# A change to a kernel

A Trainium2 kernel in raw Bass. Each change is traced through the code before it is run; then its result is given, and at the end why.

## The inputs

From the reference program:

~~~python
D_MODEL = 1024
BATCH = 1
SEQ = 1024
DEPTH = 2
DEC_BATCH = 1
DEC_SEQ = 32
PAST_LEN = 128
CHUNK = 64
N_MIXERS = 2
N_LAYERS_A = (DEPTH + 1) // 2
N_LAYERS_B = DEPTH // 2
A_HEADS = 16
A_HEAD_DIM = D_MODEL // A_HEADS
A_KV_HEADS = 4
A_GROUP = A_HEADS // A_KV_HEADS
IDX_HEADS = 8
IDX_DIM = 64
TOPK_MAX = 256
A_QBLOCK = CHUNK
A_Q_COLS = A_HEADS * A_HEAD_DIM
A_KV_COLS = A_KV_HEADS * A_HEAD_DIM
IDX_Q_COLS = IDX_HEADS * IDX_DIM
A_SPLITS = (A_Q_COLS, A_Q_COLS + A_KV_COLS, A_Q_COLS + 2 * A_KV_COLS,
            A_Q_COLS + 2 * A_KV_COLS + IDX_Q_COLS, A_Q_COLS + 2 * A_KV_COLS + IDX_Q_COLS + IDX_DIM)
A_IN_COLS = A_SPLITS[-1] + IDX_HEADS
IDX_SCALE = IDX_DIM ** -0.5 * IDX_HEADS ** -0.5
B_HEADS = 8
B_HEAD_DIM = D_MODEL // (2 * B_HEADS)
B_QBLOCK = 128
B_IN_COLS = 3 * B_HEADS * 2 * B_HEAD_DIM
D_FF = -(-8 * D_MODEL // (3 * 256)) * 256
PLE_DIM = 256
ALPHA = (2 * DEPTH) ** 0.25
BETA = (8 * DEPTH) ** -0.25
LN_EPS = 1e-5
_drawn_inputs = setup_inputs
def setup_inputs(seed: int = 0) -> dict:
    key = jax.random.key(seed)
    ks = jax.random.split(key, 24)
    n = jax.random.normal
    f32 = jnp.float32
    return {
        'x_prompt': n(ks[0], (BATCH, SEQ, D_MODEL), f32),
        'x_sample': n(ks[1], (DEC_BATCH, DEC_SEQ, D_MODEL), f32),
        'cache_a_k': n(ks[2], (N_LAYERS_A, DEC_BATCH, PAST_LEN, A_KV_HEADS, A_HEAD_DIM), f32),
        'cache_a_v': n(ks[3], (N_LAYERS_A, DEC_BATCH, PAST_LEN, A_KV_HEADS, A_HEAD_DIM), f32),
        'cache_a_kidx': n(ks[4], (N_LAYERS_A, DEC_BATCH, PAST_LEN, IDX_DIM), f32),
        'cache_b_k': n(ks[5], (N_LAYERS_B, DEC_BATCH, PAST_LEN, B_HEADS, 2 * B_HEAD_DIM), f32),
        'cache_b_v': n(ks[6], (N_LAYERS_B, DEC_BATCH, PAST_LEN, B_HEADS, 2 * B_HEAD_DIM), f32),
        'p_prompt': n(ks[7], (DEPTH, BATCH, SEQ, PLE_DIM), f32),
        'p_sample': n(ks[8], (DEPTH, DEC_BATCH, DEC_SEQ, PLE_DIM), f32),
        'a_w_in': n(ks[9], (N_LAYERS_A, D_MODEL, A_IN_COLS), f32) * D_MODEL ** -0.5,
        'a_w_out': n(ks[10], (N_LAYERS_A, A_Q_COLS, D_MODEL), f32) * (A_Q_COLS ** -0.5 * BETA),
        'b_w_in': n(ks[11], (N_LAYERS_B, D_MODEL, B_IN_COLS), f32) * D_MODEL ** -0.5,
        'b_lambda': n(ks[12], (N_LAYERS_B, 4, B_HEAD_DIM), f32) * 0.1,
        'b_subln': 1.0 + 0.02 * n(ks[13], (N_LAYERS_B, 2 * B_HEAD_DIM), f32),
        'b_w_out': n(ks[14], (N_LAYERS_B, 2 * B_HEADS * B_HEAD_DIM, D_MODEL), f32) * ((2 * B_HEADS * B_HEAD_DIM) ** -0.5 * BETA),
        'ffn_w13': n(ks[15], (DEPTH, D_MODEL, 2 * D_FF), f32) * D_MODEL ** -0.5,
        'ffn_w2': n(ks[16], (DEPTH, D_FF, D_MODEL), f32) * (D_FF ** -0.5 * BETA),
        'ple_w_proj': n(ks[17], (DEPTH, PLE_DIM, D_MODEL), f32) * (PLE_DIM ** -0.5 * BETA),
        'ple_w_gate': n(ks[18], (DEPTH, D_MODEL, D_MODEL), f32) * D_MODEL ** -0.5,
        'ln_gain': 1.0 + 0.02 * n(ks[19], (DEPTH, 2, D_MODEL), f32),
        'ln_bias': 0.02 * n(ks[20], (DEPTH, 2, D_MODEL), f32),
    }
def setup_inputs(seed=0):
    import zlib
    import numpy as np
    out = dict(_drawn_inputs(seed))
    spreads = {}
    factors = {}
    for name, (base, spread) in spreads.items():
        noise = np.random.default_rng([zlib.crc32(name.encode()), seed]).standard_normal(out[name].shape)
        drawn = base * np.exp(spread * noise) if base else spread * noise
        out[name] = __import__('jax').numpy.asarray(drawn.astype(out[name].dtype))
    for name, factor in factors.items():
        out[name] = (out[name] * factor).astype(out[name].dtype)
    return out
~~~

## The kernel

This version passes the check below. Parts that the changes do not touch are left out, as marked.

~~~python
import math
from contextlib import ExitStack
import concourse.bass as bass
from concourse import mybir
ALU = mybir.AluOpType
ACT = mybir.ActivationFunctionType
F32 = mybir.dt.float32
F32R = mybir.dt.float32r
P = 128
D = 1024
KC = D // P
SEQ, NEW, PAST = 1024, 32, 128
TOK = SEQ + NEW
PIECES = 3
TP = TOK // PIECES
QT = SEQ // P
SAMPLE = QT
CHUNK = 64
# ... lines 19 to 21 left out
BH = 8
# ... lines 23 to 28 left out
BIG = 1.0e30
BARRED = -3.0e38
TAKEN = -3.3e38
TAKEN_BELOW = -3.2e38
LOWEST = -3.4e38
IDX_SCALE = IDXD ** -0.5 * IDXH ** -0.5
LAMBDA_INIT = 0.8 - 0.6 * math.exp(-0.3)
A_IN = 2120
QI0, KI0 = 1536, 2048
KEYCOLS = TOK + PAST
VBLK = QT + 2
VNEW, VCACHE = QT, QT + 1
def keys_of(tile):
    return P * (tile + 1) if tile < QT else PAST + NEW
def bias_at(tile):
    return P * tile * (tile + 1) // 2
def logit_parts(tile):
    if tile == SAMPLE:
        return [(0, P, TOK), (P, NEW, SEQ)]
    L = keys_of(tile)
    return [(a, max(256, min(512, L - a)), a) for a in range(0, L, 512)]
def first_query(tile):
    return P * tile if tile < QT else TOK - P
class Core:
    pass
# ... lines 54 to 60 stand in the diff
        plan[name] = (tuple(base), slots)
        for s in range(4):
            base[s] += passes * slots.count(s)
    return plan
PLAN = ring_plan()
def turn(phase, i, u):
    base, slots = PLAN[phase]
    s = slots[u]
    return s, i * slots.count(s) + (base[s] + slots[:u].count(s))
def load_unit(c, sp, phase, i, u, parts, kc):
    s, n = turn(phase, i, u)
    sp.wait_ge(c.split[s], 2 * n + 2)
    for dst, src in parts:
        sp.dma_start(dst(c.w_raw[s][:, 0:kc]), src).then_inc(c.loaded[s], 32 // len(parts))
def whole(t):
    return t
def split_unit(c, pool, phase, i, u, kc):
    s, n = turn(phase, i, u)
    pool.wait_ge(c.loaded[s], 32 * n + 32)
    pool.wait_ge(c.used[s], n + 1)
    nc = c.nc
    zero = c.zeros[:, :].rearrange("p (a b) -> p a b", a=1).to_broadcast([P, kc, P])
    nc.gpsimd.tensor_tensor(c.w_hi[s][:, 0:kc], c.w_raw[s][:, 0:kc], zero, ALU.add).then_inc(c.split[s], 1)
    pool.wait_ge(c.split[s], 2 * n + 3)
    nc.gpsimd.tensor_tensor(c.w_lo[s][:, 0:kc], c.w_raw[s][:, 0:kc], c.w_hi[s][:, 0:kc].bitcast(F32),
                            ALU.subtract).then_inc(c.split[s], 1)
def unit_ready(c, pe, phase, i, u):
    s, n = turn(phase, i, u)
    pe.wait_ge(c.split[s], 2 * n + 4)
    return s
def piece_done(c, mm, t, sem, s):
    mm.then_inc(sem, 1) if t < PIECES - 1 else mm.then_inc(c.used[s], 1)
def await_piece(c, eng, phase, i, u, t, sem, before):
    if t < PIECES - 1:
        eng.wait_ge(sem, 2 * before + t + 1)
    else:
        s, n = turn(phase, i, u)
        eng.wait_ge(c.used[s], n + 2)
def product(c, out, terms):
    last, n = None, 0
    for (wh, wl), (xh, xl) in terms:
        for w, x in ((wh, xh), (wh, xl), (wl, xh)):
            last = c.nc.tensor.matmul(out, w, x, start=(n == 0), stop=(n == 3 * len(terms) - 1))
            n += 1
    return last
def unit_product(c, out, s, kc, xh, xl, t, cols=P):
    return product(c, out, [((c.w_hi[s][:, k, 0:cols], c.w_lo[s][:, k, 0:cols]),
                             (xh[:, k, piece(t)], xl[:, k, piece(t)])) for k in range(kc)])
def piece(t):
    return slice(TP * t, TP * t + TP)
def bank(c, b, n=512):
    return c.psum[:, 512 * b:512 * b + n]
def load_x(c):
# ... lines 114 to 119 left out
    s_nat = [c.sem("x_loaded0"), c.sem("x_loaded1")]
    s_tail, s_par = c.sem("x_sample_loaded"), c.sem("params_loaded")
    s_t, s_hi, s_lo = c.sem("x_transposed"), c.sem("x_hi_done"), c.sem("x_lo_done")
    s_c, s_l = c.sem("const_steps"), c.sem("lambda_steps")
    x = c.dram["x_prompt"].rearrange("b (t p) d -> (b t) p d", p=P)
    def sync(sp):
        sp.dma_start(nat[:, 0], x[0]).then_inc(s_nat[0], 16)
        sp.dma_start(nat[:, 1], x[1]).then_inc(s_nat[1], 16)
        sp.dma_start(par[0:32, :], c.dram["ln_gain"].rearrange("l w (k p) -> (l w k) p", p=P)).then_inc(s_par, 16)
        sp.dma_start(par[32:64, :], c.dram["ln_bias"].rearrange("l w (k p) -> (l w k) p", p=P)).then_inc(s_par, 16)
        sp.dma_start(par[64:65, :], c.dram["b_subln"]).then_inc(s_par, 16)
        sp.dma_start(par[65:66, :], c.dram["b_subln"]).then_inc(s_par, 16)
        sp.dma_start(lam[:, :], c.dram["b_lambda"].rearrange("l a d -> l (a d)").to_broadcast([P, 256])).then_inc(s_par, 16)
# ... lines 133 to 137 left out
        sp.dma_start(nat[0:NEW, 0], c.dram["x_sample"].rearrange("b t d -> (b t) d")).then_inc(s_tail, 16)
    def pool(g):
        nc.gpsimd.memset(c.zeros[:, :], 0.0).then_inc(s_c, 1)
        nc.gpsimd.memset(c.ident[:, :], 0.0).then_inc(s_c, 1)
        nc.gpsimd.memset(c.mean_d[:, :], 1.0 / D).then_inc(s_c, 1)
# ... lines 143 to 145 left out
        nc.gpsimd.affine_select(out=c.ident[:, :], in_=c.ident[:, :], compare_op=ALU.not_equal, fill=1.0,
                                base=0, pattern=[[-1, P]], channel_multiplier=1).then_inc(s_c, 1)
        nc.gpsimd.iota(c.dist[:, :], pattern=[[-1, SEQ]], base=SEQ - P, channel_multiplier=1,
                       allow_small_or_imprecise_dtypes=True).then_inc(s_c, 1)
        for s in range(4):
            g.sem_inc(c.split[s], 2)
    def tensor(pe):
# ... lines 153 to 156 left out
        with pe.Fori(0, 4) as i:
            for j in (0, 1):
                pe.wait_ge(s_nat[j], 16 * i + 16)
                for b in (0, 1):
                    pe.wait_ge(s_lo, 4 * i + 2 * j + b + 1)
                    for k in range(4):
                        mm = nc.tensor.transpose(bank(c, 2 * j + b)[:, P * k:P * k + P],
# ... lines 164 to 166 left out
        for k in range(KC):
            mm = nc.tensor.transpose(bank(c, 4)[:, NEW * k:NEW * k + NEW], nat[0:NEW, 0, P * k:P * k + P],
# ... lines 169 to 175 left out
    def scalar(act):
        with act.Fori(0, 4) as i:
            for j in (0, 1):
                for bk, (ks, ts), b in places(i, j):
                    act.wait_ge(s_t, 4 * i + 2 * j + b + 5)
                    nc.scalar.activation(c.x_hi[:, ks, ts], bank(c, bk).rearrange("p (k t) -> p k t", k=4),
                                         ACT.Copy).then_inc(s_hi, 1)
        act.wait_ge(s_t, 21)
        nc.scalar.activation(c.x_hi[:, :, SEQ:TOK], bank(c, 4, KC * NEW).rearrange("p (k t) -> p k t", k=KC),
                             ACT.Copy).then_inc(s_hi, 1)
        act.wait_ge(s_l, 2)
        nc.scalar.activation(lsum[:, 2:4], lsum[:, 0:2], ACT.Exp).then_inc(s_l, 1)
# ... lines 188 to 221 left out
def index_projection(c):
    nc = c.nc
    base = c.bias_bytes
# ... lines 225 to 233 left out
    s_p, s_hi, s_lo = c.sem("idx_pieces"), c.sem("idx_hi_done"), c.sem("idx_lo_done")
# ... lines 235 to 237 left out
    def sync(sp):
        for u in range(4):
            load_unit(c, sp, "index", 0, u, [(whole, w[:, :, QI0 + P * u:QI0 + P * u + P])], KC)
        load_unit(c, sp, "index", 0, 4, [(lambda t: t[:, :, 0:72], w[:, :, KI0:KI0 + 72])], KC)
        sp.wait_ge(c.phase_over, 3)
        sp.dma_start(cache[:, :], c.dram["cache_a_kidx"][0, 0]).then_inc(s_ca, 16)
        sp.wait_ge(s_nat, 2)
        sp.dma_start(c.dram["new_a_kidx_prompt"][0, 0].rearrange("(t p) d -> p t d", p=P),
                     kw_nat[:, 0:QT, 0:IDXD]).then_inc(s_out, 16)
        sp.dma_start(c.dram["new_a_kidx_sample"][0, 0], kw_nat[P - NEW:P, QT, 0:IDXD]).then_inc(s_out, 16)
    def pool(g):
        for u in range(5):
            split_unit(c, g, "index", 0, u, KC)
# ... lines 251 to 315 left out
        at = P * (QT - 1 - t) if t < QT else (SEQ - P) - 32
        return c.dist[:, at:at + n]
    def tensor(pe):
        for n, (t, h) in enumerate(work):
            L, q, ch, m = keys_of(t), first_query(t), h // 2, h % 2
            if n >= 4:
                pe.wait_ge(s_relu, n - 3)
            rows = slice(64 * m, 64 * m + 64)
            parts = logit_parts(t)
            for at, w, key in parts:
                o = c.psum[:, 1024 * (n % 4) + at:1024 * (n % 4) + at + w]
                last = product(c, o, [((c.qi[0][rows, ch, q:q + P], c.qi[1][rows, ch, q:q + P]),
                                       (c.ki[0][rows, key:key + w], c.ki[1][rows, key:key + w]))])
            last.then_inc(s_dot, 1)
    def scalar(act):
        for n, (t, h) in enumerate(work):
            L = keys_of(t)
            act.wait_ge(s_dot, n + 1)
            if n >= 2:
                act.wait_ge(s_acc, n - 1)
            nc.scalar.activation(relu[n % 2][:, 0:L], c.psum[:, 1024 * (n % 4):1024 * (n % 4) + L],
                                 ACT.Relu).then_inc(s_relu, 1)
# ... lines 338 to 346 left out
        step = 4
# ... lines 348 to 381 left out
def attention(c, kind):
    nc = c.nc
    A = kind == "A"
# ... lines 385 to 388 left out
    no = c.phase_no
    at = c.bias_bytes if A else 0
    def place(nm, shape, dt, size=None):
        nonlocal at
        t = c.at(nm + kind, shape, dt, at)
        n = 4
        for x in shape[1:]:
            n *= x
        at += -(-n // 32) * 32
        return t
    q_hi, q_lo = place("q_hi", [P, TOK], F32R), place("q_lo", [P, TOK], F32R)
    k_hi, k_lo = place("k_hi", [P, KEYCOLS], F32R), place("k_lo", [P, KEYCOLS], F32R)
# ... lines 401 to 403 left out
    pt = place("pt", [P, slots, 512 // wide, 2, wide], F32R)
    kc_nat = place("k_cache", [P, P], F32)
# ... lines 406 to 408 left out
        dist = place("dist", [P, SEQ + PAST + NEW], F32)
    stat = place("stat", [P, 3, 10], F32)
    p_at = at
    prob = place("prob", [P, 3, 2, SEQ], F32)
    v_col = c.at("v_col" + kind, [P, TOK], F32, p_at)
    k_col = v_col if A else c.at("k_colB", [P, TOK], F32, p_at + 8192)
    k_nat = c.at("k_nat" + kind, [P, 9, P], F32, p_at + 16384)
    assert c.base + at <= c.end, (c.base + at, c.end)
    S = lambda n: c.sem(n + kind)
    s_piece, s_phi, s_plo = S("pieces"), S("pieces_hi"), S("pieces_lo")
    s_nt, s_nhi, s_nlo = S("rows_transposed"), S("rows_hi"), S("rows_done")
    s_cache, s_out = S("cache_loaded"), S("rows_stored")
    s_s, s_t, s_nb, s_exp, s_norm = S("logits"), S("logits_read"), S("row_max"), S("exp_done"), S("probs_ready")
    s_small, s_cleared = S("small_steps"), S("max_cleared")
    s_pt, s_pthi, s_ptlo = S("probs_transposed"), S("probsT_hi"), S("probsT_lo")
    s_o, s_oe = S("outputs"), S("outputs_read")
    s_dist, s_iota = S("dist_scaled"), S("dist_counted")
# ... lines 426 to 429 left out
    def groups(t):
        b = blocks(t)
        return [b[j:j + per] for j in range(0, len(b), per)]
    first_group, g = [], 0
    for _, t in steps:
# ... lines 435 to 438 left out
    def columns(a, at):
        return a[0, 0].rearrange("s h d -> s (h d)")[:, bass.ds(at, wd)]
# ... lines 441 to 446 left out
        def weights(start, width, at):
            return w[:, :, start:][:, :, bass.ds(at, width)]
# ... lines 449 to 460 left out
    def pool(g):
        if not A:
            g.wait_ge(c.phase_over, 3 * no)
            nc.gpsimd.iota(dist[:, 0:SEQ], pattern=[[-1, SEQ]], base=SEQ - P, channel_multiplier=1,
                           allow_small_or_imprecise_dtypes=True).then_inc(s_iota, 1)
            nc.gpsimd.iota(dist[:, SEQ:], pattern=[[-1, PAST + NEW]], base=NEW, channel_multiplier=1,
                           allow_small_or_imprecise_dtypes=True).then_inc(s_iota, 1)
        with g.Fori(0, passes) as i:
            for u in range(3):
                split_unit(c, g, name, i, u, KC)
    def tensor(pe):
        def unit(i, u, pieces=range(PIECES)):
            s = unit_ready(c, pe, name, i, u)
            for t in pieces:
                o = bank(c, unit_banks[u][t], TP)
                last = unit_product(c, o, s, KC, c.x_hi, c.x_lo, t)
                piece_done(c, last, t, s_piece, s)
        def row_group(i, n, src, tiles, extra=None):
# ... lines 479 to 579 left out
        def exps(i, s, maps):
            g2, t = steps[s]
            L = keys_of(t)
            act.wait_ge(s_nb, i * N + s + 1)
            for m in maps:
                sigma = 2.0 ** (-(2 * g2 + m + 1) / 2) if A else 1.0
                nc.scalar.activation(prob[:, s % 3, m, 0:L], prob[:, s % 3, m, 0:L], ACT.Exp,
                                     bias=stat[:, s % 3, 2 + m:3 + m], scale=sigma,
                                     accum_out=stat[:, s % 3, 4 + m:5 + m]).then_inc(s_exp, 1)
# ... lines 589 to 677 left out
    def vector(v):
# ... lines 679 to 684 left out
        def read_logits(i, s, m):
            g2, t = steps[s]
            L, sl = keys_of(t), s % 3
# ... lines 688 to 704 left out
        def normalise(i, s):
            g2, t = steps[s]
            L, sl = keys_of(t), s % 3
# ... lines 708 to 710 left out
            p0, p1 = prob[:, sl, 0, 0:L], prob[:, sl, 1, 0:L]
# ... lines 712 to 721 left out
        def transposed(i, s, some):
            t = steps[s][1]
            for j, gr in list(enumerate(groups(t)))[some]:
                n = first_group[s] + j
                v.wait_ge(s_pthi, 2 * (i * GROUPS + n + 1))
                sl, b = n % slots, bank(c, turn_banks[n % 3]).rearrange("p (x w) -> p x w", w=wide)
# ... lines 728 to 735 left out
        def take_output(i, s):
# ... lines 737 to 756 left out
        if not A:
            v.wait_ge(s_iota, 2)
            nc.vector.scalar_tensor_tensor(out=dist[:, :], in0=dist[:, :], scalar=-1.0, in1=dist[:, :],
                                           op0=ALU.mult, op1=ALU.max).then_inc(s_dist, 1)
            v.wait_ge(s_dist, 1)
            nc.vector.memset(dist[0:64, SEQ - CHUNK:SEQ], BIG).then_inc(s_dist, 1)
            v.wait_ge(s_dist, 2)
            nc.vector.tensor_scalar(dist[:, :], dist[:, :], 0.5, None, ALU.mult).then_inc(s_dist, 1)
            v.wait_ge(s_dist, 3)
        with v.Fori(0, passes) as i:
            def rows_of(n):
                b = bank(c, 4 + n % 2)
                if n == 0:
                    v.wait_ge(s_nhi, HI_ROWS * i + 1)
                    nc.vector.tensor_tensor(v_lo[:, VCACHE, :], vc_nat[:, :], v_hi[:, VCACHE, :].bitcast(F32),
                                            ALU.subtract).then_inc(s_nlo, 1)
                r = n % 3
                rows = k_nat if A or n >= 3 else v_nat
# ... lines 775 to 792 left out
                if r < 2:
                    nc.vector.tensor_copy(rows[:, 4 * r:4 * r + 4, :], b.rearrange("p (t d) -> p t d", t=4)).then_inc(s_nlo, 1)
                else:
                    nc.vector.tensor_copy(rows[0:NEW, QT, :], b[0:NEW, 0:P]).then_inc(s_nlo, 1)
            def k_piece(t):
                v.wait_ge(s_phi, 9 * i + (0 if A else 3) + t + 1)
                if A:
                    b = unit_banks[0][t]
                    src = c.psum[0:64, 512 * b:512 * b + TP]
# ... lines 802 to 822 left out
                rows_of(4)
                q_piece(i, 8, 2, 2, 0)
                rows_of(5)
            for s in range(N + 3):
                if A and s == QT + 1:
                    for t in range(PIECES):
                        q_piece(i, 6 + t, t, 2, 1)
                if s >= 3:
                    take_output(i, s - 3)
                if s < N:
                    read_logits(i, s, 0)
                if 2 <= s < N + 2:
                    transposed(i, s - 2, slice(0, 2))
                if s < N:
                    read_logits(i, s, 1)
                if 2 <= s < N + 2:
                    transposed(i, s - 2, slice(2, 3))
                if 1 <= s <= N:
                    normalise(i, s - 1)
                if 2 <= s < N + 2:
                    transposed(i, s - 2, slice(3, None))
            if A:
                nc.vector.tensor_scalar(c.bias[:, :], c.bias[:, :], 0.25, None, ALU.mult).then_inc(s_dist, 1)
                v.wait_ge(s_dist, i + 1)
            else:
# ... lines 848 to 853 stand in the diff
    o_hi = c.at("o_hi" + kind, [P, KC, TOK], F32R, 0)
    o_lo = c.at("o_lo" + kind, [P, KC, TOK], F32R, 33792)
    if kind == "B":
        sq = c.at("o_sq", [P, PIECES, KC, TP], F32, 33792)
        root = c.at("o_root", [P, PIECES, TP], F32, 67584)
        pick = c.at("o_pick", [P, 2 * BH - 1], F32, 67584 + 4 * TOK)
    S = lambda n: c.sem(n + kind)
    s_hi, s_lo, s_p, s_y = S("o_hi_done"), S("o_lo_done"), S("out_pieces"), S("out_added")
    if kind == "B":
        s_sq, s_ms, s_sd, s_rs = S("o_squares"), S("o_mean_sq"), S("o_rooted"), S("o_scaled")
        s_pick, s_rec, s_bc = S("o_picker"), S("o_reciprocal"), S("o_spread")
    w = (c.dram["a_w_out"] if kind == "A" else c.dram["b_w_out"])[0].rearrange("(k p) n -> p k n", p=P)
    def sync(sp):
        with sp.Fori(0, 4) as i:
            for u in (0, 1):
                load_unit(c, sp, name, i, u, [(whole, w[:, :, bass.ds(2 * P * i + P * u, P)])], KC)
    def pool(g):
        with g.Fori(0, 4) as i:
            for u in (0, 1):
                split_unit(c, g, name, i, u, KC)
    def tensor(pe):
        if kind == "B":
            for t in range(PIECES):
                pe.wait_ge(s_sq, t + 1)
                pe.wait_ge(s_pick, 2)
                for h in range(BH):
                    mm = nc.tensor.matmul(c.psum[0:BH, 512 * t:512 * t + TP], pick[:, BH - 1 - h:2 * BH - 1 - h],
                                          sq[:, t, h, :], start=(h == 0), stop=(h == BH - 1))
                mm.then_inc(s_ms, 1)
            for t in range(PIECES):
                pe.wait_ge(s_rec, t + 1)
                for h in range(BH):
# ... lines 886 to 888 left out
                    nc.tensor.matmul(bank(c, 3 + n % 5, TP), c.ident[0:BH, h:h + 1].to_broadcast([BH, P]),
                                     root[0:BH, t, :], start=True, stop=True).then_inc(s_bc, 1)
            pe.wait_ge(s_rs, 3 * BH)
        with pe.Fori(0, 4) as i:
            for u in (0, 1):
                s = unit_ready(c, pe, name, i, u)
                for t in range(PIECES):
                    pe.wait_ge(s_lo, t + 1)
                    pe.wait_ge(s_y, 6 * i + 3 * u + t + 1)
                    last = unit_product(c, bank(c, 3 * u + t, TP), s, KC, o_hi, o_lo, t)
                    piece_done(c, last, t, s_p, s)
    def scalar(act):
        if kind == "B":
            for t in range(PIECES):
                nc.scalar.activation(sq[:, t], c.o_col[:, :, piece(t)], ACT.Square).then_inc(s_sq, 1)
            for t in range(PIECES):
                act.wait_ge(s_ms, t + 1)
                nc.scalar.activation(root[0:BH, t, :], c.psum[0:BH, 512 * t:512 * t + TP], ACT.Sqrt,
                                     bias=c.eps[0:BH, :]).then_inc(s_sd, 1)
        for t in range(PIECES):
            if kind == "B":
                act.wait_ge(s_rs, BH * (t + 1))
            nc.scalar.activation(o_hi[:, :, piece(t)], c.o_col[:, :, piece(t)], ACT.Copy).then_inc(s_hi, 1)
    def vector(v):
        if kind == "B":
            nc.vector.memset(pick[:, :], 0.0).then_inc(s_pick, 1)
            v.wait_ge(s_pick, 1)
            nc.vector.memset(pick[:, BH - 1:BH], 1.0 / P).then_inc(s_pick, 1)
            for t in range(PIECES):
                v.wait_ge(s_sd, t + 1)
                nc.vector.reciprocal(root[0:BH, t, :], root[0:BH, t, :]).then_inc(s_rec, 1)
            for t in range(PIECES):
                for h in range(BH):
# ... lines 922 to 924 left out
                    nc.vector.scalar_tensor_tensor(out=o, in0=o, scalar=c.rms_gain[:, :], in1=bank(c, 3 + n % 5, TP),
                                                   op0=ALU.mult, op1=ALU.mult).then_inc(s_rs, 1)
            v.wait_ge(s_ms, 3)
        for t in range(PIECES):
            v.wait_ge(s_hi, t + 1)
            nc.vector.tensor_tensor(o_lo[:, :, piece(t)], c.o_col[:, :, piece(t)], o_hi[:, :, piece(t)].bitcast(F32),
                                    ALU.subtract).then_inc(s_lo, 1)
        v.wait_ge(s_lo, 3)
        v.sem_inc(s_y, 6)
        with v.Fori(0, 4) as i:
            for u in (0, 1):
                for t in range(PIECES):
# ... lines 937 to 939 left out
                    await_piece(c, v, name, i, u, t, s_p, 2 * i + u)
# ... lines 941 to 946 left out
def layer_norm(c, layer, which):
# ... lines 948 to 954 left out
    s_mean, s_d, s_sq, s_var, s_sd, s_r, s_full, s_hi, s_lo = c.ln_sems
# ... lines 956 to 958 left out
    def pool(g):
        if last_one:
            return
        for t in range(PIECES - 1):
            g.wait_ge(s_full, KC * (done + t + 1))
            g.wait_ge(s_hi, KC * (done + t + 1))
            nc.gpsimd.tensor_tensor(c.x_lo[:, :, piece(t)], c.o_col[:, :, piece(t)],
                                    c.x_hi[:, :, piece(t)].bitcast(F32), ALU.subtract).then_inc(s_lo, 1)
    def tensor(pe):
        for t in range(PIECES):
            for k in range(KC):
                mm = nc.tensor.matmul(bank(c, t, TP), c.mean_d[:, :], c.o_col[:, k, piece(t)],
                                      start=(k == 0), stop=(k == KC - 1))
            mm.then_inc(s_mean, 1)
        for t in range(PIECES):
            pe.wait_ge(s_sq, done + t + 1)
            for k in range(KC):
                mm = nc.tensor.matmul(bank(c, 3 + t, TP), c.mean_d[:, :], sq[t % 2][:, k, :],
                                      start=(k == 0), stop=(k == KC - 1))
            mm.then_inc(s_var, 1)
    def scalar(act):
# ... lines 980 to 987 left out
        for t in range(PIECES):
            act.wait_ge(s_r, 2 * (done + t) + 2)
            if not last_one:
                for k in range(KC):
                    nc.scalar.activation(c.x_hi[:, k, piece(t)], c.o_col[:, k, piece(t)], ACT.Identity,
                                         bias=par(1, k), scale=par(0, k)).then_inc(s_hi, 1)
    def vector(v):
# ... lines 995 to 999 left out
        def scale(t):
# ... lines 1001 to 1026 left out
def ffn(c, layer):
# ... lines 1028 to 1033 left out
    S = lambda n: c.sem(n + tag)
    s_pn, s_pt, s_ph, s_pl = S("p_loaded"), S("p_transposed"), S("p_hi_done"), S("p_lo_done")
# ... lines 1036 to 1044 left out
    no = c.phase_no
# ... lines 1046 to 1060 left out
    def pool(g):
        with g.Fori(0, KC // 2) as i:
            for j in (0, 1):
                split_unit(c, g, ple, i, 2 * j, KC)
                split_unit(c, g, ple, i, 2 * j + 1, 2)
        with g.Fori(0, PAIRS) as i:
            for u in range(6):
                split_unit(c, g, fn, i, u, KC)
    def tensor(pe):
# ... lines 1070 to 1081 left out
        with pe.Fori(0, KC // 2) as i:
            for j in (0, 1):
# ... lines 1084 to 1089 left out
                for t in range(PIECES):
                    pe.wait_ge(s_t, 6 * i + 3 * j + t + 1)
                    last = unit_product(c, bank(c, 3 + t, TP), s, 2, p_hi, p_lo, t)
                    piece_done(c, last, t, s_pp, s)
        pe.wait_ge(s_t, 3 * KC + 3)
        with pe.Fori(0, PAIRS) as i:
            for j in (0, 1):
                s = unit_ready(c, pe, fn, i, 2 * j)
                for t in range(PIECES):
# ... lines 1099 to 1101 left out
                    last = unit_product(c, bank(c, t, TP), s, KC, c.x_hi, c.x_lo, t)
                    piece_done(c, last, t, s_g, s)
                s = unit_ready(c, pe, fn, i, 2 * j + 1)
                for t in range(PIECES):
# ... lines 1106 to 1108 left out
                    last = unit_product(c, bank(c, 3 + t, TP), s, KC, c.x_hi, c.x_lo, t)
# ... lines 1110 to 1112 left out
            for t in range(PIECES):
                pe.wait_ge(s_hl, 6 * i + 3 + t + 1 + 3)
                for m in range(KC):
# ... lines 1116 to 1124 left out
                    for j in (0, 1):
                        s = turn(fn, i, 4 + j)[0]
                        for k, (w, h) in enumerate(((c.w_hi, h_hi), (c.w_hi, h_lo), (c.w_lo, h_hi))):
                            mm = nc.tensor.matmul(o, w[s][:, m, :], h[:, j, piece(t)],
# ... lines 1129 to 1159 left out
    def vector(v):
# ... lines 1161 to 1185 left out
        with v.Fori(0, PAIRS) as i:
# ... lines 1187 to 1199 left out
            for t in range(PIECES):
                for m in range(KC):
# ... lines 1202 to 1207 left out
                    nc.vector.tensor_tensor(o, bank(c, (6 + m) % 8, TP), o, ALU.add).then_inc(s_da, 1)
        v.wait_ge(s_da, 24 * PAIRS + 24)
    return sync, pool, tensor, scalar, vector
def store_y(c):
    nc = c.nc
    rows = c.at("y_rows", [P, 4, D], F32, 32768)
    s_t, s_c, s_s = c.sem("y_transposed"), c.sem("y_copied"), [c.sem(f"y_stored{j}") for j in range(4)]
    def sync(sp):
        for t in range(QT + 1):
            n = P if t < QT else NEW
            sp.wait_ge(s_c, 2 * t + 2)
            dst = c.dram["y_prompt"][0, P * t:P * t + P, :] if t < QT else c.dram["y_sample"][0]
            sp.dma_start(dst, rows[0:n, t % 4, :]).then_inc(s_s[t % 4], 16)
        for j in range(4):
            sp.wait_ge(s_s[j], 16 * len(range(j, QT + 1, 4)))
    def tensor(pe):
        for t in range(QT + 1):
            n = P if t < QT else NEW
            for b in (0, 1):
                k = 2 * t + b
                if k >= 8:
                    pe.wait_ge(s_c, k - 7)
                for j in range(4):
                    mm = nc.tensor.transpose(bank(c, k % 8)[0:n, P * j:P * j + P],
                                             c.o_col[:, 4 * b + j, P * t:P * t + n], c.ident[:, :])
                mm.then_inc(s_t, 1)
    def scalar(act):
        for t in range(QT + 1):
            n = P if t < QT else NEW
            for b in (0, 1):
                k = 2 * t + b
                act.wait_ge(s_t, k + 1)
                if t >= 4:
                    act.wait_ge(s_s[t % 4], 16 * (t // 4))
                nc.scalar.activation(rows[0:n, t % 4, 512 * b:512 * b + 512], bank(c, k % 8)[0:n, :], ACT.Copy).then_inc(s_c, 1)
# ... lines 1243 to 1253 left out
def program(nc, drams):
    with ExitStack() as ctx:
        c = Core()
        c.nc = nc
        c.dram = drams
        c.sem = lambda n: ctx.enter_context(nc.semaphore(n))
        def sb(n, shape, dt=F32):
            return ctx.enter_context(nc.sbuf_tensor(n, shape, dt))
        c.x_rows = c.dram["x_prompt"].rearrange("b t d -> (b t) d")
        c.psum = ctx.enter_context(nc.psum_tensor("psum", [P, 8 * 512], F32))
        c.x_hi, c.x_lo = sb("x_hi", [P, KC, TOK], F32R), sb("x_lo", [P, KC, TOK], F32R)
        c.o_col = sb("o_col", [P, KC, TOK])
        c.w_raw = [sb(f"w_raw{s}", [P, KC, P]) for s in (0, 1)]
        c.w_hi = [sb(f"w_hi{s}", [P, KC, P], F32R) for s in (0, 1)]
        c.w_lo = [sb(f"w_lo{s}", [P, KC, P], F32R) for s in (0, 1)]
        c.zeros, c.ident = sb("zeros", [P, 1]), sb("ident", [P, P])
        c.mean_d = sb("mean_d", [P, P])
        c.q_scale, c.neg_sigma, c.neg_one = sb("q_scale", [P, 2]), sb("neg_sigma", [P, 2, 2]), sb("neg_one", [P, 2])
        c.eps, c.neg_lam, c.rms_gain = sb("eps", [P, 1]), sb("neg_lam", [P, 1]), sb("rms_gain", [P, 1])
        c.params, c.idx_w = sb("params", [P, 66]), sb("idx_w", [P, 9, 8])
        c.end = nc.sbuf_usable_end
        c.base = (nc.sbuf_base + 63) // 64 * 64
        arena = sb("arena", [P, (c.end - c.base) // 4 - 16])
        c.at = lambda n, shape, dt, off: nc.alloc_sbuf_tensor_at(n, shape, dt, offset=c.base + off)
        bias_cols = bias_at(QT) + PAST + NEW
        c.bias_bytes = 4 * bias_cols
        for s in (0, 1):
            c.w_raw.append(c.at(f"w_raw{s + 2}", [P, KC, P], F32, 51456 + 4096 * s))
            c.w_hi.append(c.at(f"w_hi{s + 2}", [P, KC, P], F32R, 59648 + 4096 * s))
            c.w_lo.append(c.at(f"w_lo{s + 2}", [P, KC, P], F32R, 67840 + 4096 * s))
        c.bias = c.at("bias", [P, bias_cols], F32, 0)
        c.dist = c.at("dist", [P, SEQ], F32, (c.end - c.base - 4096) // 64 * 64)
        c.loaded, c.split, c.used = ([c.sem(f"{n}{s}") for s in range(4)] for n in ("w_loaded", "w_split", "w_used"))
        c.phase_over = c.sem("phase_over")
        c.phase_no = 0
# ... lines 1289 to 1295 stand in the diff
        def compute(eng, which):
            for n, phase in enumerate(c.phases):
                if phase[which]:
                    phase[which](eng)
                eng.drain().then_inc(c.phase_over, 1)
                eng.wait_ge(c.phase_over, 3 * n + 3)
                for also in phase[5:]:
                    also(eng)
        block = ctx.enter_context(nc.Block())
        @block.sync
        def _(sp):
            for phase in c.phases:
                if phase[0]:
                    phase[0](sp)
        @block.gpsimd
        def _(pool):
            for phase in c.phases:
                if phase[1]:
                    phase[1](pool)
        @block.tensor
        def _(pe):
            compute(pe, 2)
        @block.scalar
        def _(act):
            compute(act, 3)
        @block.vector
        def _(dve):
# ... lines 1323 to 1334 left out
    for name, shape in OUTS:
# ... lines 1336 to 1339 left out
~~~

## The check

Each version is built for the chip and then run in the instruction-level simulator with its race detector on. The run must end, and the outputs must be finite and agree with the reference within bounds. A version can fail by a data race, a semaphore race, a deadlock, NaN or inf, wrong values, a read of memory that it has not written, or a refusal by the build. The simulator fills memory that was never written with NaN and refuses most reads of bytes that still belong to an earlier tile.

## Change 1, to the kernel above

~~~diff
--- before.py
+++ after.py
@@ -54,7 +54,7 @@
 def ring_plan():
     phases = [("index", 1, [0, 1, 0, 1, 0]), ("attnA", KV, [0, 1, 0]), ("outA", 4, [0, 1]),
               ("ple0", KC // 2, [0, 1, 2, 3]), ("ffn0", DFF // P // 2, [0, 1, 0, 1, 2, 3]),
-              ("attnB", BH, [0, 1, 0]), ("outB", 4, [0, 1]),
+              ("attnB", BH // 2, [0, 1, 0, 1, 0, 1]), ("outB", 4, [0, 1]),
               ("ple1", KC // 2, [0, 1, 2, 3]), ("ffn1", DFF // P // 2, [0, 1, 0, 1, 2, 3])]
     base, plan = [0] * 4, {}
     for name, passes, slots in phases:
@@ -848,6 +848,337 @@
                 nc.vector.tensor_scalar(dist[:, :], dist[:, :], 0.5, None, ALU.mult).then_inc(s_dist, 1)
                 v.wait_ge(s_dist, i + 4)
     return sync, pool, tensor, scalar, vector
+def first_blocks(t):
+    return list(range(t + 1)) if t < QT else [VCACHE, VNEW]
+def attention_b(c):
+    nc = c.nc
+    at = 0
+    def place(nm, shape, dt):
+        nonlocal at
+        t = c.at(nm + "B", shape, dt, at)
+        n = 4
+        for x in shape[1:]:
+            n *= x
+        at += -(-n // 32) * 32
+        return t
+    q_hi, q_lo = place("q_hi", [P, TOK], F32R), place("q_lo", [P, TOK], F32R)
+    k_hi, k_lo = place("k_hi", [P, 2, KEYCOLS], F32R), place("k_lo", [P, 2, KEYCOLS], F32R)
+    vals = place("vals", [P, 2, VBLK, P], F32)
+    col = place("vk_col", [P, TOK], F32)
+    k_nat, kc_nat = place("k_nat", [P, 9, P], F32), place("k_cache", [P, P], F32)
+    prob, pt = place("prob", [P, 3, 2, SEQ], F32), place("pt", [P, 2, 4, P], F32)
+    dist = place("dist", [P, SEQ + PAST + NEW], F32)
+    stat = place("stat", [P, 3, 6], F32)
+    assert c.base + at <= c.end, (c.base + at, c.end)
+    S = lambda n: c.sem(n + "B")
+    s_piece, s_col, s_hi, s_drained = S("pieces"), S("columns_copied"), S("pieces_hi"), S("pieces_read")
+    s_rt, s_rows = S("rows_transposed"), S("rows_read")
+    s_cache, s_vout, s_kout = S("cache_loaded"), S("v_rows_stored"), S("k_rows_stored")
+    s_logit, s_read, s_exp = S("logits"), S("logits_read"), S("exp_done")
+    s_rec, s_second, s_norm = S("sums_inverted"), S("second_scaled"), S("probs_ready")
+    s_tr, s_pt, s_o, s_oe = S("probs_transposed"), S("probsT_copied"), S("outputs"), S("outputs_read")
+    s_iota, s_dist, s_chi = S("dist_counted"), S("dist_steps"), S("k_cache_hi")
+    no = c.phase_no
+    name = "attnB"
+    w = c.dram["b_w_in"][0].rearrange("(k p) n -> p k n", p=P)
+    STEPS = BH * (QT + 1)
+    V, K, Q = 0, 1, 2
+    MAIN = 6
+    ROWS = 7
+    FIRST_BANKS = (6, 0, 1, 2, 3, 6, 0, 1, 6)
+    slope = lambda h: 2.0 ** -(h + 1)
+    def unit(h, u):
+        return h // 2, 3 * (h % 2) + u
+    def groups(t):
+        b = first_blocks(t)
+        return [b[j:j + 4] for j in range(0, len(b), 4)]
+    groups_before = [0]
+    for g in range(STEPS):
+        groups_before.append(groups_before[-1] + len(groups(g % 9)))
+    def items(h):
+        if h == BH:
+            return [[] for _ in range(9)]
+        return [[(V, 0)], [(V, 1)], [(V, 2), ("rows", 0)], [(K, 0), ("rows", 1)], [(K, 1), ("rows", 2)],
+                [(K, 2), ("rows", 3)], [(Q, 0), ("rows", 4)], [(Q, 1), ("rows", 5)], [(Q, 2)]]
+    def piece_bank(h, u, t):
+        return FIRST_BANKS[3 * u + t] if h == 0 else MAIN
+    def row_tiles(r):
+        return (range(0, 4), range(4, 8), (QT,))[r % 3]
+    def columns(a, h):
+        return a[0, 0].rearrange("s h d -> s (h d)")[:, P * h:P * h + P]
+    def in_tiles(a, h):
+        return a[0, 0].rearrange("(t p) h d -> p t (h d)", p=P)[:, :, P * h:P * h + P]
+    def sync(sp):
+        def weights(h, u):
+            at = ((2 * D, D, 0)[u]) + P * h
+            load_unit(c, sp, name, *unit(h, u), [(whole, w[:, :, at:at + P])], KC)
+        for u in (V, K, Q):
+            weights(0, u)
+        sp.wait_ge(c.phase_over, 3 * no)
+        for h in range(BH):
+            if h >= 1:
+                sp.wait_ge(s_rows, 6 * h)
+            sp.dma_start(kc_nat[:, :], columns(c.dram["cache_b_k"], h)).then_inc(s_cache, 16)
+            if h >= 2:
+                sp.wait_ge(s_o, 9 * (h - 1))
+            sp.dma_start(vals[:, h % 2, VCACHE, :], columns(c.dram["cache_b_v"], h)).then_inc(s_cache, 16)
+            if h + 1 < BH:
+                weights(h + 1, V)
+            sp.wait_ge(s_rows, 6 * h + 3)
+            sp.dma_start(in_tiles(c.dram["new_b_v_prompt"], h), vals[:, h % 2, 0:QT, :]).then_inc(s_vout, 16)
+            sp.dma_start(columns(c.dram["new_b_v_sample"], h), vals[0:NEW, h % 2, VNEW, :]).then_inc(s_vout, 16)
+            if h + 1 < BH:
+                weights(h + 1, K)
+            sp.wait_ge(s_rows, 6 * h + 6)
+            sp.dma_start(in_tiles(c.dram["new_b_k_prompt"], h), k_nat[:, 0:QT, :]).then_inc(s_kout, 16)
+            sp.dma_start(columns(c.dram["new_b_k_sample"], h), k_nat[0:NEW, QT, :]).then_inc(s_kout, 16)
+            if h + 1 < BH:
+                weights(h + 1, Q)
+        sp.wait_ge(s_vout, 32 * BH)
+        sp.wait_ge(s_kout, 32 * BH)
+    def pool(g):
+        split_unit(c, g, name, 0, 0, KC)
+        split_unit(c, g, name, 0, 1, KC)
+        g.wait_ge(c.phase_over, 3 * no)
+        nc.gpsimd.iota(dist[:, 0:SEQ], pattern=[[-1, SEQ]], base=SEQ - P, channel_multiplier=1,
+                       allow_small_or_imprecise_dtypes=True).then_inc(s_iota, 1)
+        nc.gpsimd.iota(dist[:, SEQ:], pattern=[[-1, PAST + NEW]], base=NEW, channel_multiplier=1,
+                       allow_small_or_imprecise_dtypes=True).then_inc(s_iota, 1)
+        for h in range(BH):
+            for u in (V, K, Q):
+                if (h, u) not in ((0, V), (0, K)):
+                    split_unit(c, g, name, *unit(h, u), KC)
+    def tensor(pe):
+        def bank_read(h, n):
+            if n < 3:
+                pe.wait_ge(s_col, 6 * h + n + 1)
+            else:
+                pe.wait_ge(s_drained, 6 * h + n - 2)
+        def project(h, u, t):
+            s = unit_ready(c, pe, name, *unit(h, u))
+            n = 3 * u + t
+            b = piece_bank(h, u, t)
+            before = [x for x in range(n) if piece_bank(h, x // 3, x % 3) == b]
+            if before:
+                bank_read(h, before[-1])
+            elif h >= 1:
+                bank_read(h - 1, 8)
+            last = unit_product(c, bank(c, b, TP), s, KC, c.x_hi, c.x_lo, t)
+            piece_done(c, last, t, s_piece, s)
+        def turn_rows(h, r):
+            pe.wait_ge(s_col, 6 * h + (2, 3, 3, 5, 6, 6)[r])
+            if 6 * h + r >= 1:
+                pe.wait_ge(s_rows, 6 * h + r)
+            b = bank(c, ROWS)
+            for j, t in enumerate(row_tiles(r)):
+                cols = P if t < QT else NEW
+                mm = nc.tensor.transpose(b[0:cols, P * j:P * j + P], col[:, P * t:P * t + cols], c.ident[:, :])
+            if r == 5:
+                pe.wait_ge(s_cache, 32 * h + 32)
+                mm = nc.tensor.transpose(b[:, P:2 * P], kc_nat[:, :], c.ident[:, :])
+            mm.then_inc(s_rt, 1)
+        def item(h, what):
+            if what[0] == "rows":
+                turn_rows(h, what[1])
+            else:
+                project(h, *what)
+        def logits(g):
+            h, t = divmod(g, 9)
+            q, hb = first_query(t), h % 2
+            pe.wait_ge(s_drained, 6 * h + (4 if t < 2 else 5 if t < 5 else 6))
+            if t == SAMPLE:
+                pe.wait_ge(s_rows, 6 * h + 6)
+            if g >= 1:
+                pe.wait_ge(s_read, 2 * g)
+            parts = logit_parts(t)
+            for a, n, key in parts:
+                for j, (x, y) in enumerate(((q_hi, k_hi), (q_hi, k_lo), (q_lo, k_hi))):
+                    for m in (0, 1):
+                        rows = slice(64 * m, 64 * m + 64)
+                        mm = nc.tensor.matmul(c.psum[:, 1024 * m + a:1024 * m + a + n], x[rows, q:q + P],
+                                              y[rows, hb, key:key + n], start=(j == 0), stop=(j == 2))
+                        if j == 2 and a == parts[-1][0]:
+                            mm.then_inc(s_logit, 1)
+        def turn_over(g):
+            t = g % 9
+            pe.wait_ge(s_norm, g + 1)
+            if g >= 1:
+                pe.wait_ge(s_oe, g)
+            for j, gr in enumerate(groups(t)):
+                for x, blk in enumerate(gr):
+                    key = P * (4 * j + x)
+                    n = NEW if blk == VNEW else P
+                    mm = nc.tensor.transpose(bank(c, 4 + j)[0:n, P * x:P * x + P], prob[:, g % 3, 0, key:key + n],
+                                             c.ident[:, :])
+                mm.then_inc(s_tr, 1)
+        def multiply(g):
+            h, t = divmod(g, 9)
+            pe.wait_ge(s_pt, groups_before[g + 1])
+            if t == SAMPLE:
+                pe.wait_ge(s_cache, 32 * h + 32)
+            blks = first_blocks(t)
+            for x, blk in enumerate(blks):
+                n = NEW if blk == VNEW else P
+                mm = nc.tensor.matmul(bank(c, 4, P), vals[0:n, h % 2, blk, :], pt[0:n, x // 4, x % 4, :],
+                                      start=(x == 0), stop=(x == len(blks) - 1))
+            mm.then_inc(s_o, 1)
+        for step in items(0):
+            for what in step:
+                item(0, what)
+        for g in range(STEPS + 2):
+            todo = items(g // 9 + 1)[g % 9] if g < STEPS else []
+            if g < STEPS:
+                logits(g)
+            if g >= 2:
+                turn_over(g - 2)
+            for what in todo[:1]:
+                item(g // 9 + 1, what)
+            if g >= 2:
+                multiply(g - 2)
+            for what in todo[1:]:
+                item(g // 9 + 1, what)
+    def scalar(act):
+        def project(h, u, t):
+            i, v = unit(h, u)
+            await_piece(c, act, name, i, v, t, s_piece, 3 * h + u)
+            src = bank(c, piece_bank(h, u, t), TP)
+            if u == V:
+                nc.scalar.activation(col[:, piece(t)], src, ACT.Copy).then_inc(s_col, 1)
+            elif u == K:
+                nc.scalar.activation(k_hi[:, h % 2, piece(t)], src, ACT.Copy).then_inc(s_hi, 1)
+                nc.scalar.activation(col[:, piece(t)], src, ACT.Copy).then_inc(s_col, 1)
+            else:
+                nc.scalar.activation(q_hi[:, piece(t)], src, ACT.Copy, scale=-0.125 / slope(h)).then_inc(s_hi, 1)
+        def rows(h, r):
+            if r > 2:
+                return
+            act.wait_ge(s_rt, 6 * h + r + 1)
+            b = bank(c, ROWS)
+            if r == 0 and h >= 2:
+                act.wait_ge(s_vout, 32 * (h - 1))
+            if r < 2:
+                nc.scalar.activation(vals[:, h % 2, 4 * r:4 * r + 4, :], b.rearrange("p (t d) -> p t d", t=4),
+                                     ACT.Copy).then_inc(s_rows, 1)
+            else:
+                nc.scalar.activation(vals[0:NEW, h % 2, VNEW, :], b[0:NEW, 0:P], ACT.Copy).then_inc(s_rows, 1)
+        def item(h, what):
+            if what[0] == "rows":
+                rows(h, what[1])
+            else:
+                project(h, *what)
+        def copy_turned(g):
+            t = g % 9
+            if g >= 1:
+                act.wait_ge(s_o, g)
+            for j, gr in enumerate(groups(t)):
+                act.wait_ge(s_tr, groups_before[g] + j + 1)
+                b = bank(c, 4 + j).rearrange("p (x q) -> p x q", x=4)
+                if t == SAMPLE:
+                    nc.scalar.activation(pt[:, 0, 0, :], b[:, 0], ACT.Copy)
+                    nc.scalar.activation(pt[0:NEW, 0, 1, :], b[0:NEW, 1], ACT.Copy).then_inc(s_pt, 1)
+                else:
+                    nc.scalar.activation(pt[:, j, 0:len(gr), :], b[:, 0:len(gr)], ACT.Copy).then_inc(s_pt, 1)
+        def exps(g):
+            L, sl = keys_of(g % 9), g % 3
+            for m in (0, 1):
+                act.wait_ge(s_read, 2 * g + m + 1)
+                nc.scalar.activation(prob[:, sl, m, 0:L], prob[:, sl, m, 0:L], ACT.Exp, bias=stat[:, sl, m:m + 1],
+                                     scale=-1.0, accum_out=stat[:, sl, 2 + m:3 + m]).then_inc(s_exp, 1)
+        def take_output(g):
+            h, t = divmod(g, 9)
+            act.wait_ge(s_o, g + 1)
+            q, n = (P * t, P) if t < QT else (SEQ, NEW)
+            nc.scalar.activation(c.o_col[:, h, q:q + n], bank(c, 4)[:, P - n:P], ACT.Copy).then_inc(s_oe, 1)
+        for step in items(0):
+            for what in step:
+                item(0, what)
+        for g in range(STEPS + 2):
+            todo = items(g // 9 + 1)[g % 9] if g < STEPS else []
+            if g >= 2:
+                copy_turned(g - 2)
+            if g < STEPS:
+                exps(g)
+            for what in todo[:1]:
+                item(g // 9 + 1, what)
+            if g >= 2:
+                take_output(g - 2)
+            for what in todo[1:]:
+                item(g // 9 + 1, what)
+    def vector(v):
+        def project(h, u, t):
+            if u == V:
+                return
+            v.wait_ge(s_hi, 6 * h + 3 * (u - 1) + t + 1)
+            src = bank(c, piece_bank(h, u, t), TP)
+            if u == K:
+                v.wait_ge(s_col, 6 * h + 3 + t + 1)
+                nc.vector.tensor_tensor(k_lo[:, h % 2, piece(t)], src, k_hi[:, h % 2, piece(t)].bitcast(F32),
+                                        ALU.subtract).then_inc(s_drained, 1)
+            else:
+                nc.vector.scalar_tensor_tensor(out=q_lo[:, piece(t)], in0=src, scalar=-0.125 / slope(h),
+                                               in1=q_hi[:, piece(t)].bitcast(F32), op0=ALU.mult,
+                                               op1=ALU.subtract).then_inc(s_drained, 1)
+        def rows(h, r):
+            if r <= 2:
+                return
+            v.wait_ge(s_rt, 6 * h + r + 1)
+            b = bank(c, ROWS)
+            if r == 3 and h >= 1:
+                v.wait_ge(s_kout, 32 * h)
+            if r < 5:
+                j = 4 * (r - 3)
+                nc.vector.tensor_copy(k_nat[:, j:j + 4, :], b.rearrange("p (t d) -> p t d", t=4)).then_inc(s_rows, 1)
+            else:
+                nc.vector.tensor_copy(k_hi[:, h % 2, TOK:KEYCOLS], b[:, P:2 * P]).then_inc(s_chi, 1)
+                nc.vector.tensor_copy(k_nat[0:NEW, QT, :], b[0:NEW, 0:P])
+                v.wait_ge(s_chi, h + 1)
+                nc.vector.tensor_tensor(k_lo[:, h % 2, TOK:KEYCOLS], b[:, P:2 * P],
+                                        k_hi[:, h % 2, TOK:KEYCOLS].bitcast(F32), ALU.subtract).then_inc(s_rows, 1)
+        def item(h, what):
+            if what[0] == "rows":
+                rows(h, what[1])
+            else:
+                project(h, *what)
+        def read_logits(g):
+            h, t = divmod(g, 9)
+            L, sl = keys_of(t), g % 3
+            o = P * (QT - 1 - t) if t < QT else SEQ
+            v.wait_ge(s_logit, 2 * g + 2)
+            for m in (0, 1):
+                nc.vector.tensor_tensor_reduce(prob[:, sl, m, 0:L], c.psum[:, 1024 * m:1024 * m + L], dist[:, o:o + L],
+                                               slope(h), -LOWEST, ALU.add, ALU.min,
+                                               stat[:, sl, m:m + 1]).then_inc(s_read, 1)
+        def normalise(g):
+            L, sl = keys_of(g % 9), g % 3
+            v.wait_ge(s_exp, 2 * g + 2)
+            nc.vector.reciprocal(stat[:, sl, 4:6], stat[:, sl, 2:4]).then_inc(s_rec, 1)
+            p0, p1 = prob[:, sl, 0, 0:L], prob[:, sl, 1, 0:L]
+            v.wait_ge(s_rec, g + 1)
+            nc.vector.tensor_scalar(p1, p1, stat[:, sl, 5:6], c.neg_lam[:, :], ALU.mult, ALU.mult).then_inc(s_second, 1)
+            v.wait_ge(s_second, g + 1)
+            nc.vector.scalar_tensor_tensor(out=p0, in0=p0, scalar=stat[:, sl, 4:5], in1=p1, op0=ALU.mult,
+                                           op1=ALU.add).then_inc(s_norm, 1)
+        v.wait_ge(s_iota, 2)
+        nc.vector.scalar_tensor_tensor(out=dist[:, :], in0=dist[:, :], scalar=-1.0, in1=dist[:, :],
+                                       op0=ALU.mult, op1=ALU.max).then_inc(s_dist, 1)
+        v.wait_ge(s_dist, 1)
+        nc.vector.memset(dist[0:64, SEQ - CHUNK:SEQ], BIG).then_inc(s_dist, 1)
+        v.wait_ge(s_dist, 2)
+        for step in items(0):
+            for what in step:
+                item(0, what)
+        for g in range(STEPS + 2):
+            todo = items(g // 9 + 1)[g % 9] if g < STEPS else []
+            if g < STEPS:
+                read_logits(g)
+            if 1 <= g <= STEPS:
+                normalise(g - 1)
+            for what in todo:
+                item(g // 9 + 1, what)
+    def rows_stored(eng):
+        eng.wait_ge(s_vout, 32 * BH)
+        eng.wait_ge(s_kout, 32 * BH)
+    return sync, pool, tensor, scalar, vector, rows_stored
 def out_projection(c, kind):
     nc = c.nc
     name = "out" + kind
@@ -1289,7 +1620,7 @@
         c.ln_sems = None
         c.phases = []
         for make, *args in ((load_x,), (index_projection,), (selection,), (attention, "A"), (out_projection, "A"),
-                            (layer_norm, 0, 0), (ffn, 0), (layer_norm, 0, 1), (attention, "B"), (out_projection, "B"),
+                            (layer_norm, 0, 0), (ffn, 0), (layer_norm, 0, 1), (attention_b,), (out_projection, "B"),
                             (layer_norm, 1, 0), (ffn, 1), (layer_norm, 1, 1), (store_y,))[:LIMIT]:
             c.phase_no = len(c.phases)
             c.phases.append(make(c, *args))
~~~

### Trace

1. Hunks.
 - `ring_plan`: attnB becomes 4 passes of six units on ring slots 0 and 1.
 - New `first_blocks` and `attention_b`: an arena layout from offset 0 (`q_*`, two-slot `k_*` and `vals`, `vk_col`, `k_nat`, `prob`, `pt`, `dist`, `stat`), PSUM banks 0-3 logits, 4-5 turned probabilities and output, 6 projections, 7 row transposes, and new semaphores ending in B.
 - Phase list: `(attention_b,)` replaces `(attention, "B")`, with `rows_stored` as `phase[5]`.

2. Ring. `unit(h, u)` is `h // 2, 3 * (h % 2) + u`, so head 0 uses slots 0,1,0 and head 1 uses 1,0,1. Each slot gets 3 units a pass, 12 in all, and `base[s] += passes * slots.count(s)` adds 12. `await_piece` uses `2 * before + t + 1` with before = 3h+u: head 0 V gives 1,2 and K gives 3,4. Head 7 Q has before = 23 and needs 47,48 of 48. Third pieces use `c.used`. The counts agree.

3. Space. In bytes: q 8448, k 18944, vals 10240, col 4224, k_nat and k_cache 5120, prob 24576, pt 4096, dist 4736, stat 96, total 80480. Outside the arena: x_hi, x_lo, o_col 101376 and weights 24576, plus about 1.7 KB of small tensors, near 127650. The SBUF page gives about 208 KiB (212992) usable, leaving about 85300. It fits, by about 4.8 KB, subject to the exact usable end.

4. Prologue banks. `FIRST_BANKS` gives V 6,0,1, K 2,3,6, Q 0,1,6. Does Q0 overwrite V1 in bank 0 too early? `before[-1]` is 1, so the PE waits `s_col` 2. Logits(0) writes banks 0 and 2 after `s_drained` 4, which covers K0-K2 and Q0. Tile 4 (L=640) reaches banks 1 and 3 after 5, which covers Q1. For K, DVE waits `s_col` before its read, so ACT and DVE never share the bank at once; for Q it waits `s_hi`. No conflict.

5. Single-buffered `q_hi`. Head h+1's Q0 (columns 0-351) is projected in iteration 9h+6 after logits of tile 6, queries 768 up. Q1 (352-703) follows tile 7, and Q2 (704-1055) follows the sample tile. ACT waits for the PE's piece, and the PE issued those logits earlier; the TensorE page says matmuls complete in program order. Closed.

6. `col` is shared by V and K. K0 overwrites 0-351 after the rows-0 transposes of 0-511. Rows 1 reads 512-1023, disjoint from K0. K1 comes after rows 1, and K2 after rows 2 (1024-1055). Rows 3 waits `s_col` 6h+5. These hold, and bank 7 turns on `s_rows` 6h+r, one reader per step.

7. Probability pipeline. `prob` slot g%3 is rewritten once `s_logit` 2g+2 arrives, issued after turn_over(g-3). `pt` waits `s_o` g, bank 4 waits `s_oe` g, and multiply waits `s_pt`. For g=0: one group, `s_tr` 1, `s_pt` 1, `s_o` 1, `s_oe` 1. For g=7: two groups in banks 4 and 5. For g=71: the sample, one group, two blocks. In each iteration, ACT's copy_turned precedes its other work, so PE's multiply is served. Does any cycle close? `logits(g)` needs read g-1, `turn_over(g-2)` needs normalise g-2 from DVE's iteration g-1; none does.

8. Arithmetic. If `tensor_tensor_reduce` forms (in0+in1)·scale with a min accumulator, q is scaled by -0.125/slope, so the result is -logit/8 + slope·dist. Exp with scale -1 and bias equal to the minimum is the stable softmax. The Trainium skill does not say how this call is defined. Slopes 1/2 to 1/256 match the old halving of `dist`. All 128 rows of the sample tile come from written queries.

9. Loads on `s_cache`. The kc load of head h+1 waits `s_rows` 6h+6, which lies behind the PE's wait for 32h+32. No later increment can fill that count. The V cache slot waits `s_o` 9(h-1), the last reader of head h-2.

10. K stores. `k_nat` has one buffer. DVE waits `s_kout` 32h before rows 3 of head h, and head h's stores come only after `s_rows` 6h+6. Only one head's stores are in flight at a time, so the count is unambiguous.

11. V stores. `vals` has two buffers but `s_vout` is one semaphore. ACT does `if r == 0 and h >= 2: act.wait_ge(s_vout, 32 * (h - 1))` before rewriting `vals[:, h % 2]`. For h=2 it needs 32, meaning head 0's two stores. Head 1's stores are issued after `s_rows` 9, reached at iteration 4; the wait stands at iteration 11. Does anything make head 1's stores wait for head 0's? SP waits between them are `s_rows` 6, ring splits and `s_rows` 9 (plus the earlier `s_rows` 6 before the K stores). None concerns `s_vout`; SP first waits on it after the last head. `s_kout` 32 is awaited by DVE, but concerns other DMAs.

12. Does the shared SP queue order them? The DMA page says completion is not FIFO per issuing engine, and that two in-flight DMAs sharing a semaphore can meet the earlier count with the later's increments; it asks for one semaphore per in-flight slot. So 32 can be made of head 1's increments while a head 0 store still reads `vals[:, 0]`, which ACT then overwrites. The same recurs for h=3 to 7. `store_y` uses four `y_stored` semaphores, one per buffer, while this wait has one for two buffers.

13. Phase end. `rows_stored` waits the full 256 on both semaphores on PE, ACT and DVE after `phase_over`, so outB's `o_hi` over `q_hi`, `k_hi` and `vals` follows the stores. This closes.

14. Weighing. Ring, banks, probability slots, and the K side close with named waits. What remains is `s_vout` at 32(h-1), first met at h=2: two heads' stores are in flight on one counter and nothing orders their increments. In actual timing head 0's stores likely finish long before, so values would probably be right, but an ordering check should object to the wait. A semaphore race is expected; the residual doubt is whether the detector orders same-queue stores.

Verdict before the run: it fails with a semaphore race (chance of passing: 27 in 100).

### Result

The version passed the check. It also gave the right result on a Trainium2 chip.

## Why change 1 passed

A near version failed with a data race:

~~~text
PsumBankConflict: PSUM bank conflict (core 0): PE WRITE(psum) and the earlier Activation READ(psum) both use PSUM bank 6, partitions 0-31, and nothing orders them: the earlier instruction is Activation instruction #767 and engine PE is only synchronized with Activation instructions through #764.
Prior Instruction I-10456 : ACT Activation wait:S[piecesB]>=7 out=[dt.float32@vk_colB_103_set:[[1056, 128], [1, 352]]] in=[dt.float32@psum_set+3072:[[4096, 128], [1, 352]], 0, 1, 0] func=ActivationFunctionType.Copy  update:S[columns_copiedB]++1
[cut]
~~~

From that version to this one:

~~~diff
--- before.py
+++ after.py
@@ -950,12 +950,18 @@
                     split_unit(c, g, name, *unit(h, u), KC)
     def tensor(pe):
+        def bank_read(h, n):
+            if n < 3:
+                pe.wait_ge(s_col, 6 * h + n + 1)
+            else:
+                pe.wait_ge(s_drained, 6 * h + n - 2)
         def project(h, u, t):
             s = unit_ready(c, pe, name, *unit(h, u))
             n = 3 * u + t
             b = piece_bank(h, u, t)
-            if h >= 1:
-                pe.wait_ge(s_drained, 9 * h + n)
-            elif b in FIRST_BANKS[:n]:
-                pe.wait_ge(s_drained, max(x for x in range(n) if FIRST_BANKS[x] == b) + 1)
+            before = [x for x in range(n) if piece_bank(h, x // 3, x % 3) == b]
+            if before:
+                bank_read(h, before[-1])
+            elif h >= 1:
+                bank_read(h - 1, 8)
             last = unit_product(c, bank(c, b, TP), s, KC, c.x_hi, c.x_lo, t)
             piece_done(c, last, t, s_piece, s)
@@ -980,5 +986,5 @@
             h, t = divmod(g, 9)
             q, hb = first_query(t), h % 2
-            pe.wait_ge(s_drained, 9 * h + (7 if t < 2 else 8 if t < 5 else 9))
+            pe.wait_ge(s_drained, 6 * h + (4 if t < 2 else 5 if t < 5 else 6))
             if t == SAMPLE:
                 pe.wait_ge(s_rows, 6 * h + 6)
@@ -1039,5 +1045,4 @@
             if u == V:
                 nc.scalar.activation(col[:, piece(t)], src, ACT.Copy).then_inc(s_col, 1)
-                act.sem_inc(s_drained, 1)
             elif u == K:
                 nc.scalar.activation(k_hi[:, h % 2, piece(t)], src, ACT.Copy).then_inc(s_hi, 1)
@@ -1171,5 +1176,8 @@
             for what in todo:
                 item(g // 9 + 1, what)
-    return sync, pool, tensor, scalar, vector
+    def rows_stored(eng):
+        eng.wait_ge(s_vout, 32 * BH)
+        eng.wait_ge(s_kout, 32 * BH)
+    return sync, pool, tensor, scalar, vector, rows_stored
 def out_projection(c, kind):
     nc = c.nc
~~~

The easiest place to break is the reuse of bank 6. From head 1 on, `piece_bank` returns `MAIN` for all nine pieces, so the PE overwrites what ACT has just read. `bank_read` closes this. For V1 of head 1, `before[-1]` is 0 and `pe.wait_ge(s_col, 6 * h + n + 1)` asks for 7. That is the increment attached to ACT's copy of V0, after head 0's six. K0 asks for 9, K1 for `s_drained` 7, and V0 of head 1 for `s_drained` 6.

The near version let the PE wait on `s_drained`, which ACT raised for V by a separate `act.sem_inc(s_drained, 1)`. The PSUM page of the Trainium skill gives the rule: a sequencer increment with no wait on the instruction or drain before it is no completion signal, so it belongs on the engine instruction or on a drain. The message fits. Activation #767 waits `S[piecesB]>=7` (3 units before, t = 0: V0 of head 1), reads `psum_set+3072` (bank 6) and updates `columns_copiedB`, while PE was ordered only through #764. The PE write is likely V1 of head 1.

The `s_vout` count forecast as a race was not reported, and the chip's result was right.

The trace in hindsight. Steps 11 and 12 went wrong. "`s_kout` 32 is awaited by DVE, but concerns other DMAs" was assumed, not traced. Head 0's K stores follow its V stores on SP's queue. By the DMA page's divisor rule their 128 and 32 partitions use all 16 engines, and each engine's increment is a strongly ordered write that lands after that engine's earlier writes. So `s_kout` 32 implies head 0's V stores landed. DVE waits for it before rows 3 of head 1; `s_rows` 12 then gates the PE's rows 0 of head 2, whose `s_rt` gates ACT's rewrite. The same chain serves later heads. Step 12 cited "not FIFO" and left out this half. How the detector models it is not shown.

Step 4 was right but stopped at head 0. No step visited bank 6 in heads 1 to 7, the real risk, though `bank_read` and `piece_bank` were printed.

To carry over. When a PSUM bank is reused for successive projections, check that the next write waits on an increment that proves the reading instruction complete, such as one attached to it, not on a separate `sem_inc` with no wait on the read or drain before it. Before calling a shared DMA count a race, check whether later DMAs on the same queue, using all 16 engines, are already awaited on the path.
